# A change to a kernel

A Trainium2 kernel in raw Bass. Each change is traced through the code before it is run; then its result is given, and at the end why.

## The inputs

From the reference program:

~~~python
D_MODEL = 2048
BATCH = 1
SEQ = 256
DEPTH = 1
DEC_BATCH = 8
DEC_SEQ = 8
PAST_LEN = 2048
PAGE_SIZE = 128
N_META = 16
MIX_WIDTH = D_MODEL
GLA_WIDTH = MIX_WIDTH // 2
GLA_HEADS = 4
GLA_DV = GLA_WIDTH // GLA_HEADS
GLA_DK = GLA_DV // 2
GLA_KEY_WIDTH = GLA_HEADS * GLA_DK
GLA_RANK = 16
GLA_GATE_NORM = 16.0
GLA_CHUNK = 64
S5_WIDTH = MIX_WIDTH - GLA_WIDTH
S5_GROUP = 16
S5_GROUPS = S5_WIDTH // S5_GROUP
S5_STATE = 64
N_GROUPS = 4
EXPERTS_PER_GROUP = 8
N_EXPERTS = N_GROUPS * EXPERTS_PER_GROUP
EXPERT_HIDDEN = D_MODEL // 4
TOP_K = 2
EXPERT_BLOCK = 128
EPS = 1e-6
IN_COLS = 2 * GLA_KEY_WIDTH + 2 * GLA_WIDTH + GLA_RANK + S5_WIDTH
kernel_name = 'hymba_gla_s5_hmoe_step'
~~~

The reference program's inputs, by name, type and shape:

~~~text
x_prompt: float32 [1, 256, 2048]
x_sample: float32 [8, 8, 2048]
state_gla: float32 [1, 8, 4, 128, 256]
state_s5_re: float32 [1, 8, 64, 64]
state_s5_im: float32 [1, 8, 64, 64]
meta: float32 [16, 2048]
g_mix: float32 [1, 2048]
w_in: float32 [1, 2048, 4112]
w_gk2: float32 [1, 16, 512]
b_gk: float32 [1, 512]
g_gla: float32 [1, 4, 256]
lam_re: float32 [1, 64, 64]
lam_im: float32 [1, 64, 64]
log_dt: float32 [1, 64]
s5_b_re: float32 [1, 64, 64, 16]
s5_b_im: float32 [1, 64, 64, 16]
s5_c_re: float32 [1, 64, 16, 64]
s5_c_im: float32 [1, 64, 16, 64]
d_skip: float32 [1, 64, 16]
w_glu: float32 [1, 1024, 1024]
b_glu: float32 [1, 1024]
w_out: float32 [1, 2048, 2048]
g_ffn: float32 [1, 2048]
w_rg: float32 [1, 2048, 4]
b_rg: float32 [1, 4]
w_re: float32 [1, 4, 2048, 8]
b_re: float32 [1, 4, 8]
w_gate: float32 [1, 32, 2048, 512]
w_up: float32 [1, 32, 2048, 512]
w_down: float32 [1, 32, 512, 2048]
g_final: float32 [2048]
~~~

## The kernel

This version passes the check below. Parts that the changes do not touch are left out, as marked.

~~~python
import math
from contextlib import ExitStack
import concourse.bass as bass
from concourse import mybir
F32 = mybir.dt.float32
I32 = mybir.dt.int32
U32 = mybir.dt.uint32
BF16 = mybir.dt.bfloat16
ALU = mybir.AluOpType
ACT = mybir.ActivationFunctionType
AX = mybir.AxisListType
D = 2048
KT = D // 128
N_META, SEQ, NSEQ, DSEQ = 16, 256, 8, 8
NPRE = N_META + SEQ
NS = NSEQ * DSEQ
T = NPRE + NS
TO = SEQ + NS
# ... lines 19 to 24 left out
LC = 4
NCK, NPC, NCO, MC = T // LC, NPRE // LC, TO // LC, N_META // LC
NB = NJ // 4
CL = 32
# ... lines 29 to 33 left out
NG, EPG, NE, HID = 4, 8, 32, 512
CAP = 32
EPR = 4
SLOTS = EPR * CAP
NA = 2 * TO
NOVF = (NA - 1) // (CAP + 1)
NROUND = NE // EPR
# ... lines 41 to 50 left out
NO_ROW = 4096
# ... lines 52 to 79 left out
        self.arena, self.at, self.end = arena, start, start + size
    def take(self, *shape, parts=128):
        n = int(math.prod(shape))
        a = self.arena[0:parts, self.at:self.at + n]
        self.at += n
        assert self.at <= self.end, (self.at, self.end)
        if len(shape) == 1:
            return a
        names = "abcd"[:len(shape)]
        return a.rearrange(f"p ({' '.join(names)}) -> p {' '.join(names)}", **dict(zip(names[1:], shape[1:])))
def bc(ap, axis, n):
    shape = list(ap.shape)
    assert shape[axis] == 1
    shape[axis] = n
    return ap.broadcast_to(shape)
def build(nc, A):
    ctx = ExitStack()
    with ctx:
        def sem(name):
            return ctx.enter_context(nc.semaphore(name))
        arena = ctx.enter_context(nc.sbuf_tensor("arena", [128, ARENA], F32))
        ps = ctx.enter_context(nc.psum_tensor("ps", [128, 8, 512], F32))
        SIZE_A, SIZE_B, SIZE_C, SIZE_D = 24576, 8192, 5120, 12288
        at_b = SIZE_A
# ... lines 104 to 122 left out
        rT = ra.take(8, TO)
        aT = ra.take(T)
        at_g = ra.at
        bG = ra.take(NCH, H, CL)
        wgk = ra.take(H * DK)
        ra.take(KT * RANK)
        gmask32 = ra.take(384)
        glu_t = [Region(arena, ra.at - 384, 384).take(TO), Region(arena, at_g - T, T).take(TO)]
        xr = arena[0:XT_ROWS, at_v:at_v + 3 * D].rearrange("p (t d) -> p t d", t=3)
# ... lines 132 to 144 left out
        ring = [arena[:, at_b + 4096 * i:at_b + 4096 * (i + 1)] for i in range(2)]
        r = Region(arena, at_b, SIZE_B)
        Psel = r.take(3, SLOTS)
        slot = r.take(SLOTS)
        destf = r.take(3, 2)
        toki = r.take(3).bitcast(I32)
        rowid = r.take(1).bitcast(I32)
        fold, slotL = r.take(128), r.take(128)
        Psel2 = Region(arena, r.at, 384).take(3, SLOTS)
        hsel, gfinX = r.take(512), r.take(512)
        xrow0 = Region(arena, at_c + D, D).take(D)
        yq = Region(arena, at_c + D, 512).take(512)
        xcol, wrow, wq, rowf, rowc = r.take(1), r.take(1), r.take(1), r.take(1), r.take(1)
# ... lines 158 to 163 stand in the diff
        Hs = r.take(4, CAP)
        HT = r.take(4, CAP)
        xrow = r.take(D)
        diag = Region(arena, r.at - D, D).take(3, 4, 128)
        rt = Region(arena, at_b + SIZE_B - 1024, 1024)
        mixT = Region(arena, at_c, SIZE_C).take(16, TO)
        r = Region(arena, at_c, SIZE_C)
        Os = r.take(D)
        slotB, ewtB = r.take(2, TO), r.take(2, TO)
        Wh, Wsel = r.take(2, TO), r.take(TO)
        row_scale, tok = r.take(128), r.take(3, 2)
        r = Region(arena, at_c, 8 * TO)
# ... lines 176 to 179 left out
        r = Region(arena, at_c + 8 * TO, 8 * TO)
# ... lines 181 to 185 left out
        r = Region(arena, at_c + 8 * TO, 512)
# ... lines 187 to 193 left out
        at_z = r.at
        zT = r.take(8, TO)
        at_S = r.at
# ... lines 197 to 217 left out
        ident = r.take(128)
# ... lines 219 to 235 left out
        gT = gmix
# ... lines 237 to 359 left out
        x_turned = sem("x_turned")
        hn_stored = sem("hn_stored")
        xrow_cleared = sem("xrow_cleared")
        rows_named, row_known, rows_loaded = sem("rows_named"), sem("row_known"), sem("rows_loaded")
        xT_a, xT_b = sem("xT_a"), sem("xT_b")
# ... lines 365 to 381 left out
        rows_scaled = sem("rows_scaled")
        gfinX_loaded = sem("gfinX_loaded")
# ... lines 384 to 397 left out
        TR = [128, 128, 64]
# ... lines 399 to 410 left out
        hn_rows = nc.dram_tensor("hn_rows", (TO, D), F32, kind="Internal").ap()
# ... lines 412 to 417 left out
        def _(sp):
# ... lines 419 to 487 left out
            def expert_weights(e, first, pieces, fine=False):
                step = 1 if fine else 2
                for j in pieces[::step]:
                    if j < 8:
                        name, at = ("w_gate", "w_up")[j // 2 % 2], 2 * (j // 4) + j % 2
                        src, used = A[name][0].rearrange("e (p k) n -> e p (k n)", k=KT), 4 * (j // 4) + 2 * (j % 2) + 2
                    else:
                        src, at, used = A["w_down"][0].rearrange("e (p k) n -> e p (k n)", k=4), j - 8, j + 1
                    if not fine:
                        used += 2 if j < 8 else 1
                    if first is not None:
                        sp.wait_ge(weights_used, 12 * first + (used - 12))
# ... lines 500 to 507 left out
            def store_rows(c):
                cols = slice(256 * c, 256 * c + 256)
                sp.wait_ge(h_added, 3 * c + 2)
                sp.dma_start(hn_rows[0:SEQ, cols].rearrange("(t p) d -> p t d", p=128), hrow[:, 0:2, cols]).then_inc(hn_stored, 16)
                sp.wait_ge(h_added, 3 * c + 3)
                sp.dma_start(hn_rows[SEQ:TO, cols], hrow[0:NS, 2, cols]).then_inc(hn_stored, 16)
# ... lines 514 to 548 left out
            for t in range(3):
                sp.wait_ge(fin_ready, t + 1)
                sp.dma_start(outs[t], hn[0:TR[t], t, :]).then_inc(y_stored, 16)
            sp.wait_ge(y_scattered, 32)
        @block.gpsimd
        def _(pool):
# ... lines 555 to 563 left out
            keep(ident, [[1, 128]], 0, -1).then_inc(ident_made, 1)
# ... lines 565 to 728 left out
            gp.tensor_tensor(Wr, Wr, bc(gT2.unsqueeze(2), 2, NL), ALU.mult).then_inc(wr_ready, 1)
# ... lines 730 to 743 left out
            pool.dma_start(gT, A["g_ffn"][0].rearrange("(p k) -> p k", k=KT)).then_inc(gains_loaded, 16)
# ... lines 745 to 755 left out
            st(gp.iota(toki, pattern=[[-128, 3]], base=NO_ROW, channel_multiplier=-1))
# ... lines 757 to 762 left out
            st(gp.tensor_copy(egrp.rearrange("p (g e) -> p g e", g=NG), bc(iota32i[:, 0:NG].unsqueeze(2), 2, EPG)))
            st(gp.tensor_copy(slot, sloti))
            st(gp.tensor_copy(slotp, slotpi))
            st(gp.tensor_copy(tok[:, :, 0], toki))
            st.sync()
            pool.sem_inc(rconst, 1)
            for x in range(2):
                st(gp.tensor_tensor(fold2[:, x], ident[:, 2 * CAP * x:2 * CAP * x + CAP],
                                    ident[:, 2 * CAP * x + CAP:2 * CAP * x + 2 * CAP], ALU.add))
            st(gp.tensor_copy(slotL.rearrange("p (x s) -> p x s", x=4), bc(sloti[:, SLOTS - CAP:SLOTS].unsqueeze(1), 1, 4)))
            st(gp.tensor_scalar(slotq, slotp, float(SLOTS * (NROUND - 1)), None, ALU.add))
            st(gp.tensor_tensor(x4h, hmask, iota32[:, 0:EPR], ALU.mult))
            st.sync()
            st(gp.tensor_scalar(slotL, slotL, float(SLOTS * (NROUND - 1)), None, ALU.add))
            st(gp.tensor_tensor(fold.rearrange("p (x s) -> p x s", x=4), bc(fold2[:, 0:1], 1, 4), bc(fold2[:, 1:2], 1, 4),
# ... lines 778 to 786 left out
            pool.dma_start(gfin, A["g_final"].rearrange("(a d) -> a d", a=1).broadcast_to([128, D])).then_inc(gains_loaded, 16)
            for x in range(4):
                pool.dma_start(gfinX[CAP * x:CAP * x + CAP], A["g_final"][512 * x:512 * x + 512]
                               .rearrange("(a d) -> a d", a=1).broadcast_to([CAP, 512])).then_inc(gfinX_loaded, 16)
# ... lines 791 to 806 stand in the diff
            pool.wait_ge(rows_ready, 2)
            pool.wait_ge(y_stored, 48)
            pool.wait_ge(yq_final, 1)
            pool.indirect_dma_start(out=A["y_prompt"].rearrange("b t (x d) -> (b t x) d", x=4),
                                    out_offset=bass.IndirectOffsetOnAxis(ap=row_p, axis=0), in_=yq, in_offset=None,
                                    bounds_check=4 * SEQ - 1, oob_is_err=False).then_inc(y_scattered, 16)
            pool.indirect_dma_start(out=A["y_sample"].rearrange("b t (x d) -> (b t x) d", x=4),
                                    out_offset=bass.IndirectOffsetOnAxis(ap=row_s, axis=0), in_=yq, in_offset=None,
                                    bounds_check=4 * NS - 1, oob_is_err=False).then_inc(y_scattered, 16)
        @block.scalar
        def _(act):
# ... lines 818 to 822 left out
            act.dma_start(gmix, A["g_mix"][0].rearrange("(p k) -> p k", k=KT)).then_inc(gmix_loaded, 16)
            act.wait_ge(ident_made, 1)
            def load_table(func):
                st.sync()
                st(sc.activation(warm, ident[0:1, 0:1], func))
# ... lines 828 to 834 left out
            def square(t):
# ... lines 836 to 838 left out
                ejunk = arena[0:XT_ROWS, D * (t % 2):D * (t % 2) + D]
# ... lines 840 to 849 left out
            sc.activation(MAG4, pr(X), ACT.Exp, scale=float(LC)).then_inc(trig_ready, 1)
# ... lines 851 to 891 left out
            def read_y(c):
                act.wait_ge(h_used, c + 1)
                for q in range(4):
                    for i in range(LC):
                        at = zT[32 * q:32 * q + 32, c, i:TO:LC]
                        y = sc.activation(at, ps[32 * i:32 * i + 32, YB[c % 2], NCO * q:NCO * q + NCO], ACT.Copy)
                y.then_inc(y_read, 1)
            def evacuate(p):
# ... lines 900 to 912 left out
                elif kind in "qkv":
# ... lines 914 to 919 left out
                    if kind == "v":
                        h_, dst = i // 2, vT[:, i % 2].rearrange("p c (h i) -> p c h i", i=CL)
                    else:
                        h_, dst = i, kT
# ... lines 924 to 933 left out
                elif kind == "r":
                    sc.activation(rT[:, i, :], src[:, 0:TO], ACT.Silu).then_inc(proj_read, 1)
                else:
                    if i >= 2:
                        act.wait_ge(mix_s5, i - 1)
                    sc.activation(glu_t[i % 2], src[:, 0:TO], ACT.Sigmoid, bias=bglu[:, i:i + 1]).then_inc(proj_read, 1)
# ... lines 940 to 1012 left out
            for i in range(8):
                for t in range(3):
# ... lines 1015 to 1017 left out
                    sc.activation(hjunk[0:TR[t]], hrow[0:TR[t], t, 256 * i:256 * i + 256], ACT.Square,
                                  accum_out=ssp[0:TR[t], t, i:i + 1]).then_inc(h_ss, 1)
                for k in range(2):
                    act.wait_ge(hn_turned, 2 * i + k + 1)
                    sc.activation(hT[i % 2][:, k, :], ps[:, 2 + k, 0:TO], ACT.Copy).then_inc(hnT_ready, 1)
            act.wait_ge(logits_done, 1)
            sc.activation(logT[:, 1], ps[64:64 + NL, 7, 0:TO], ACT.Copy).then_inc(logitsT_ready, 1)
# ... lines 1025 to 1034 left out
            def expert(m, i, inputs, last=False):
# ... lines 1036 to 1045 left out
                for x in range(2):
                    sc.activation(Os[CAP * i:CAP * i + CAP, 512 * x:512 * x + 512],
                                  ps[CAP * x:CAP * x + CAP, 6 + i % 2, :], ACT.Copy).then_inc(out_a, 1)
# ... lines 1049 to 1070 left out
            def token_root(t):
# ... lines 1072 to 1075 left out
                sc.activation(ssum[0:TR[t], 8 + t:9 + t], ssum[0:TR[t], 8 + t:9 + t], ACT.Sqrt).then_inc(fin_rstd[t], 1)
# ... lines 1077 to 1094 left out
        def _(dve):
            ve = nc.vector
            st = Steps(dve, dve_steps)
            def mean(t):
                v = xss[0:XT_ROWS, t:t + 1]
                dve.wait_ge(xn_sq, t + 1)
                ve.tensor_scalar(v, v, 1.0 / D, EPS, ALU.mult, ALU.add).then_inc(xn_rstd, 1)
            def inverse(t):
                dve.wait_ge(xn_sqrt, t + 1)
                ve.reciprocal(rstd_x[0:XT_ROWS, t, :], bc(xss[0:XT_ROWS, t:t + 1], 1, 128)).then_inc(xn_rstd, 1)
            def part(n):
                t, g = n // 4, n % 4
                dve.wait_ge(xn_turned, n + 1)
                ve.tensor_tensor(xnT[:, 4 * g:4 * g + 4, XT_ROWS * t:XT_ROWS * t + XT_ROWS],
                                 ps[:, XB[n % 4], 0:4 * XT_ROWS].rearrange("p (k t) -> p k t", k=4),
                                 bc(gmix[:, 4 * g:4 * g + 4].unsqueeze(2), 2, XT_ROWS), ALU.mult).then_inc(xn_ready, 1)
            def normalise(g):
# ... lines 1112 to 1116 left out
                ve.tensor_tensor(x, x, bc(rstd_row.unsqueeze(1), 1, 4), ALU.mult).then_inc(xn_ready, 1)
            dve.wait_ge(ldt_loaded, 16)
            ve.tensor_copy(ldt_x, bc(ldt_ld.unsqueeze(2), 2, P)).then_inc(ldt_spread, 1)
# ... lines 1120 to 1197 left out
            def copy_kernel(c):
                dve.wait_ge(pad_turned, 4 + 2 * c + 1)
                ve.tensor_copy(KT_, ps[:, YB[c % 2], TO:TO + 128]).then_inc(bu_read, 1)
            def kernel_blocks(c):
# ... lines 1202 to 1215 left out
                for i in range(1, 3):
                    for i_ in range(i):
                        at = 32 * (3 - i + i_)
# ... lines 1219 to 1241 left out
            def forward(c):
# ... lines 1243 to 1252 left out
                for r_ in range(2):
                    first = P1[:, r_].rearrange("p (q m) -> p q m", q=4)[:, :, NPC:NCK:DSEQ // LC]
# ... lines 1255 to 1317 left out
            ve.tensor_tensor(bp, bc(lastp, 2, CL), bp, ALU.subtract).then_inc(gate_b, 1)
            ve.tensor_tensor(bs, bc(lasts, 2, DSEQ), bs, ALU.subtract).then_inc(gate_b, 1)
# ... lines 1320 to 1344 left out
            def add_states(c, which=None):
                sample = c >= NCP
                for s_ in which or range(SPC if sample else 1):
                    dve.wait_ge(st_done, st_count(c) + (4 * (s_ // 2) + 3 + s_ % 2 if sample else 2))
                    for h_ in range(H):
                        b_, at = state_bank(c, s_, h_)
# ... lines 1351 to 1404 left out
            ve.memset(xrow0, 0.0).then_inc(xrow_cleared, 1)
# ... lines 1406 to 1410 left out
            ve.tensor_scalar(hss[:, 0:3], hss[:, 0:3], 1.0 / D, EPS, ALU.mult, ALU.add).then_inc(h_rstd, 1)
            dve.wait_ge(logitsT_ready, 1)
            ve.tensor_tensor(logT[:, 0], logT[:, 1], ps[0:NL, 7, 0:TO], ALU.add).then_inc(logitsT_ready, 1)
            dve.wait_ge(h_rstd, 2)
            ve.reciprocal(tok[:, :, 1], hss[:, 0:3]).then_inc(h_rstd, 1)
# ... lines 1416 to 1432 left out
            ve.tensor_tensor(x4, Lg[:, :, 0:NG], bc(gmx[:, :, 0:1], 2, NG), ALU.subtract).then_inc(ex_in, 1)
# ... lines 1434 to 1450 left out
            for k in range(2):
                st(ve.tensor_tensor(M[:, :, k, :], bc(iota32.unsqueeze(1), 1, 3), bc(eid[:, :, k:k + 1], 2, NE), ALU.is_equal))
# ... lines 1453 to 1455 left out
            for t in range(3):
                st(ve.tensor_tensor(Mx[:, t], M[:, t], bc(ps[:, 4, NE * t:NE * t + NE].unsqueeze(1), 1, 2), ALU.mult))
# ... lines 1458 to 1460 left out
            st(ve.tensor_scalar(u2[2], u2[0], CAP - 0.5, None, ALU.is_ge))
            st(ve.scalar_tensor_tensor(out=u2[3], in0=eid, scalar=float(CAP), in1=u2[0], op0=ALU.mult, op1=ALU.add))
            st.sync()
            st(ve.scalar_tensor_tensor(out=u2[4], in0=u2[2], scalar=float(NO_ROW), in1=u2[3], op0=ALU.mult, op1=ALU.add))
# ... lines 1465 to 1467 left out
            for t in range(3):
                dve.wait_ge(p_half, t + 1)
                ve.scalar_tensor_tensor(out=Psel[:, t], in0=slot, scalar=u2[4][:, t, 1:2], in1=Psel2[:, t],
# ... lines 1471 to 1473 left out
            st(ve.tensor_scalar(t32[0], cnt, 1.0, 1.0 / CAP, ALU.max, ALU.mult))
            st.sync()
            st(ve.tensor_scalar(t32[1], t32[0], -(CAP + 1) / (2.0 * CAP), MAGIC, ALU.add, ALU.add))
# ... lines 1477 to 1482 left out
            st(ve.tensor_tensor(u1[2], u1[0], u1[1], ALU.mult))
            st.sync()
            st(ve.reciprocal(ewt[:, :, 0:1], u1[2]))
            st.sync()
# ... lines 1487 to 1492 stand in the diff
            st(ve.tensor_tensor(ov, ovc, ov, ALU.subtract))
            st.sync()
            for t in range(3):
                st(ve.tensor_tensor(Mx[:, t], M[:, t], bc(ov.unsqueeze(1), 1, 2), ALU.mult))
# ... lines 1497 to 1501 left out
            st(ve.tensor_scalar(u2[1], u2[1], float(NE - 1), float(CAP), ALU.add, ALU.mult))
# ... lines 1503 to 1509 left out
            st(ve.tensor_tensor(ovcmp[0:1], bc(ovc[0:1, :].unsqueeze(1), 1, EPR * NOP),
                                bc(iota32[0:1, 0:EPR * NOP].unsqueeze(2), 2, NE), ALU.is_le))
# ... lines 1512 to 1516 left out
            st(ve.tensor_scalar(ovf[0:1], ovf[0:1], float(NE - 1), None, ALU.min))
# ... lines 1518 to 1523 left out
            def to_diagonals():
                for t in range(3):
                    for k in range(4):
                        src = (destf, ewt)[k // 2][0:TR[t], t, k % 2:k % 2 + 1]
                        ve.tensor_scalar(diag[0:TR[t], t, k, 0:TR[t]], ident[0:TR[t], 0:TR[t]], src, None, ALU.mult)\
                            .then_inc(diag_ready, 1)
            def spread_copies():
                for i, dst in enumerate((slotB, ewtB)):
                    dve.wait_ge(spread_done, i + 1)
                    ve.tensor_copy(dst, ps[:, 4 + 2 * i:6 + 2 * i, 0:TO]).then_inc(spread_copied, 1)
            def way_back(m, column=slotp):
                if isinstance(m, int) and m == 0:
                    dve.wait_ge(spread_copied, 2)
                elif column is not slotp:
                    dve.wait_ge(wsel_ready, m)
                    dve.wait_ge(sc_done, 6 * m)
                else:
                    dve.wait_ge(whalf, m)
                    ve.tensor_scalar(slotp, slotp, float(SLOTS), None, ALU.add).then_inc(wstep, 1)
# ... lines 1543 to 1549 left out
            def add_part(m, i, last=False):
                t, j = i // 2, i % 2
                b_ = 2 if last and j else 4
                dve.wait_ge(sc_done, 6 * m + i + 1)
                d_ = hrow[0:TR[t], t, 1024 * j:1024 * j + 1024]
                ve.tensor_tensor(d_, d_, ps[0:TR[t], b_:b_ + 2, :].rearrange("p b c -> p (b c)"), ALU.add)\
                    .then_inc(last_added if last else sc_added, 1)
# ... lines 1557 to 1563 stand in the diff
                if back:
                    for x in range(5):
                        add_part(m - 1, x)
# ... lines 1567 to 1572 stand in the diff
                if i and inputs is not None:
                    x_parts(inputs)
# ... lines 1575 to 1580 stand in the diff
                    to_diagonals()
                elif back:
                    way_back(m, column)
                elif sel is not None and not start:
                    select(sel)
                dve.wait_ge(weights_used, 12 * (n + 1))
                if not first:
                    dve.wait_ge(sc_done, 6 * m)
                for x in range(2, 4):
                    ve.tensor_copy(Os[CAP * i:CAP * i + CAP, 512 * x:512 * x + 512],
                                   ps[CAP * x:CAP * x + CAP, 6 + i % 2, :]).then_inc(out_b, 1)
                if late:
                    spread_copies()
# ... lines 1594 to 1615 stand in the diff
            def select(m):
                dve.wait_ge(p_ready, 3 * m)
                ve.tensor_scalar(slot, slot, float(SLOTS), None, ALU.add).then_inc(p_step, 1)
                dve.wait_ge(p_step, m)
                for t in range(3):
                    ve.tensor_scalar(Psel[:, t], slot, destf[:, t, 0:1], None, ALU.is_equal).then_inc(p_half, 1)
                dve.wait_ge(p_half, 3 * m + 3)
                for t in range(3):
                    ve.scalar_tensor_tensor(out=Psel[:, t], in0=slot, scalar=destf[:, t, 1:2], in1=Psel[:, t],
# ... lines 1625 to 1631 left out
            with dve.Fori(1, NROUND - 2) as m:
# ... lines 1633 to 1636 left out
            expert(NROUND - 2, 0, None, NROUND - 1)
            for i in range(1, EPR):
                expert(NROUND - 2, i, None, None, NROUND if i == EPR - 1 else None)
            dve.wait_ge(whalf, NROUND - 1)
            st(ve.tensor_scalar(slotp, slotp, float(SLOTS), None, ALU.add))
            st.sync()
            n_over = dve.value_load(novf[0:1, 0:1], min_val=0, max_val=NOP)
            with dve.Fori(0, NOP) as o:
                with dve.If(n_over > o):
                    expert(o + (NROUND - 1), 0, o + (NROUND - 1), None, o + (NROUND + 1))
                    for i in range(1, EPR):
                        expert(o + (NROUND - 1), i, None)
                dve.nop()
            dve.wait_ge(gains_loaded, 4 * 16)
            def last_norm(t):
                rr = slice(0, TR[t])
                x_ = ssum[rr, 8 + t:9 + t]
                dve.wait_ge(fin_rstd[t], 1)
                ve.tensor_scalar(x_, x_, 1.0 / D, EPS, ALU.mult, ALU.add).then_inc(fin_ss[t], 1)
# ... lines 1656 to 1660 left out
            m_last = n_over + (NROUND - 1)
# ... lines 1662 to 1667 left out
            for t in range(3):
                ve.tensor_scalar(Psel[:, t], slotL, destf[:, t, 0:1], None, ALU.is_equal).then_inc(p_half, 1)
            dve.wait_ge(p_half, 3 * (m_last + 3))
            for t in range(3):
                ve.scalar_tensor_tensor(out=Psel[:, t], in0=slotL, scalar=destf[:, t, 1:2], in1=Psel[:, t],
# ... lines 1673 to 1676 left out
            add_part(m_last, 1, True)
            add_part(m_last, 2, True)
            last_norm(0)
            add_part(m_last, 3, True)
# ... lines 1681 to 1687 stand in the diff
            ve.tensor_tensor(rowf, rowf, xcol, ALU.add).then_inc(rowf_ready, 1)
            dve.wait_ge(rowf_ready, 2)
            ve.tensor_copy(row_p, rowf).then_inc(rows_ready, 1)
            ve.tensor_scalar(rowc, rowf, 4.0 * SEQ, 4.0 * NO_ROW, ALU.is_lt, ALU.mult).then_inc(rowf_ready, 1)
# ... lines 1692 to 1705 left out
                .then_inc(yq_ready, 1)
            dve.wait_ge(yq_folded, 1)
            ve.tensor_scalar(ssq[:, 1:2], ps[:, 1, 2:3], 1.0 / D, EPS, ALU.mult, ALU.add).then_inc(yq_root, 1)
            dve.wait_ge(yq_root, 2)
# ... lines 1710 to 1716 stand in the diff
        def _(pe):
            te = nc.tensor
            pe.wait_ge(ident_made, 1)
            pe.wait_ge(lam_loaded, 32)
            for r_ in range(2):
                te.transpose(ps[:, 4, NJ * r_:NJ * r_ + NJ], lam_ld[:, r_, :], ident[0:NJ, 0:NJ])
            pe.wait_ge(ldt_spread, 1)
            te.transpose(ps[:, 4, 2 * NJ:3 * NJ], ldt_x.rearrange("j g p -> j (g p)"), ident[0:NJ, 0:NJ]).then_inc(prm_turned, 1)
            for n in range(12):
# ... lines 1726 to 1729 left out
                for k in range(4):
                    mm = te.transpose(ps[:, XB[n % 4], XT_ROWS * k:XT_ROWS * k + XT_ROWS],
                                      xr[:, t, 4 * g + k:D:KT], ident[0:XT_ROWS, 0:XT_ROWS])
                mm.then_inc(xn_turned, 1)
            def spread_rstd():
                pe.wait_ge(xn_rstd, 6)
                for t in range(3):
                    mm = te.matmul(rstd_ps[:, XT_ROWS * t:XT_ROWS * t + XT_ROWS], rstd_x[0:XT_ROWS, t, :],
                                   ident[0:XT_ROWS, 0:XT_ROWS], start=True, stop=True)
                mm.then_inc(xn_rstd, 1)
            def turn_states():
                pe.wait_ge(prm_ready, 1)
                pe.wait_ge(vec_loaded, 80)
                te.transpose(ps[:, 4, 3 * NJ:3 * NJ + 36], vec_ld, ident[0:36, 0:36])
                te.transpose(ps[:, 4, 5 * NJ:6 * NJ], d_ld.rearrange("j i x -> j (i x)"), ident[0:NJ, 0:NJ])
                pe.wait_ge(c_loaded, 96)
                for m in range(4):
                    mm = te.transpose(ps[:, 7, 128 * m:128 * m + 128], st_ld[:, m, :], ident)
# ... lines 1748 to 1772 left out
            def s5_in(c):
# ... lines 1774 to 1776 left out
                te.transpose(ps[:, YB[c % 2], TO:TO + 128], KT_, ident).then_inc(pad_turned, 1)
# ... lines 1778 to 1844 left out
            def states(c, s_, heads):
                for h_ in heads:
                    rows = slice(CL * h_, CL * h_ + CL)
                    b_, at = state_bank(c, s_, h_)
# ... lines 1849 to 1915 left out
            for c in range(NCH - 1):
                pe.wait_ge(o_scaled, c + 1)
                for hf in range(2):
# ... lines 1919 to 1921 left out
                    te.transpose(ps[:, XB[n % 4], 0:128], o_all[:, c, 128 * hf:128 * hf + 128], ident).then_inc(o_turned, 1)
# ... lines 1923 to 1931 left out
            def turn_h(i):
# ... lines 1933 to 1942 left out
                for k in range(2):
                    te.transpose(ps[:, 2 + k, SEQ:TO], hrow[0:NS, 2, 256 * i + 128 * k:256 * i + 128 * k + 128],
                                 ident[0:NS, 0:NS]).then_inc(hn_turned, 1)
# ... lines 1946 to 1954 left out
            for i in range(8):
# ... lines 1956 to 1958 left out
                for t in range(3):
                    if t == 2 and i:
                        pe.wait_ge(h_added, 3 * i)
                    elif i >= 2:
                        pe.wait_ge(h_added, 3 * (i - 2) + t + 1)
                    for m in range(16):
# ... lines 1965 to 1967 left out
                        else:
                            for x in range(2):
                                mm = te.matmul(ps[NS * x:NS * x + NS, OB[i % 2][t], 0:128], mixT[:, m, SEQ:TO],
# ... lines 1971 to 1979 left out
            for t in range(3):
                mm = te.transpose(ps[0:TR[t], 4, NL * t:NL * t + NL], logT[:, 0, 128 * t:128 * t + TR[t]], ident[0:NL, 0:NL])
            mm.then_inc(logits_turned, 1)
            pe.wait_ge(m_ready, 1)
            for t in range(4):
                for t2 in range(min(t + 1, 3)):
                    mm = te.matmul(ps[:, 4, NE * t:NE * t + NE], (tri16 if t2 == t else ones16)[0:TR[t2]], M01[0:TR[t2], t2, :],
                                   start=(t2 == 0), stop=(t2 == min(t, 2)))
            mm.then_inc(rank_done, 1)
            def gather(m, quarters=range(4), sel=0):
                pe.wait_ge(p_ready, 3 * (sel + 1))
# ... lines 1991 to 1999 stand in the diff
                                           Psel[0:TR[t], t, :], start=(t == 0), stop=(t == 2))
                    mm.then_inc(x_turned, 1)
            def name_first_rows():
                for t in range(3):
# ... lines 2004 to 2031 stand in the diff
                for k in range(4):
                    if k >= 2:
                        pe.wait_ge(out_a, 2 * k - 2)
                        pe.wait_ge(out_b, 2 * k - 2)
                    for t in range(3):
                        mm = te.matmul(ps[:, 4 + k, 128 * t:128 * t + TR[t]], ones[0:TR[t], :],
                                       diag[0:TR[t], t, k, 0:TR[t]], start=True, stop=True)
                    if k % 2:
                        mm.then_inc(spread_done, 1)
            def add_back(m, i, last=False):
                t, j = i // 2, i % 2
                b_ = 2 if last and i % 2 else 4
                rows = slice(0, SLOTS - CAP if last else SLOTS)
# ... lines 2045 to 2051 left out
                elif not last:
                    pe.wait_ge(sc_added, 6 * m + i)
                elif i >= 2:
                    pe.wait_ge(last_added, i - 1)
                for x in range(2):
                    mm = te.matmul(ps[0:TR[t], b_ + x, :], Wsel[rows, 128 * t:128 * t + TR[t]],
                                   Os[rows, 1024 * j + 512 * x:1024 * j + 512 * x + 512], start=True, stop=True)
                mm.then_inc(sc_done, 1)
            def take_rows(m):
                pe.wait_ge(p_ready, 3 * (m + 3))
                for t in range(3):
                    te.matmul(ps[:, 1, 0:1], Psel[0:TR[t], t, :], tok[0:TR[t], t, 0:1], start=(t == 0), stop=(t == 2))
                pe.wait_ge(wrow_ready, 1)
                pe.wait_ge(rconst, 2)
                te.matmul(ps[:, 1, 1:2], fold[SLOTS - CAP:SLOTS, :], wrow[SLOTS - CAP:SLOTS], start=True, stop=True)\
                  .then_inc(rows_named, 1)
                pe.wait_ge(last_added, 6)
                for t in range(3):
                    for x in range(4):
                        mm = te.matmul(ps[CAP * x:CAP * x + CAP, 6, :], Psel[0:TR[t], t, CAP * x:CAP * x + CAP],
                                       hrow[0:TR[t], t, 512 * x:512 * x + 512], start=(t == 0), stop=(t == 2))
                mm.then_inc(hsel_done, 1)
            def expert(m, i, inputs, ahead=None, rows_of=None):
                n, first = EPR * m + i, isinstance(m, int) and m == 0
                back = i == 0 and not first
                start = first and not i
                late = first and i == 1
# ... lines 2079 to 2098 stand in the diff
                        pe.wait_ge(piece_loaded[2 * q], 16 * (n + 1))
                        pe.wait_ge(piece_loaded[2 * q + 2], 16 * (n + 1))
                    elif last or (first and i == 1):
                        pe.wait_ge(piece_loaded[2 * q - 1], 32 if last else 16)
                        pe.wait_ge(piece_loaded[2 * q + 1], 32 if last else 16)
                    for k in range(2):
                        for x in range(4):
                            up, at = x // 2, 2 * k + x % 2
                            mm = te.matmul(ps[CAP * x:CAP * x + CAP, 0, :], xT[:, 4 * q + at, CAP * i:CAP * i + CAP],
                                           wpiece[4 * (q // 2) + 2 * up + q % 2][:, HID * at:HID * at + HID],
                                           start=(q == 0 and k == 0), stop=(q == 3 and k == 1))
                        if k == 1:
                            mm.then_inc(weights_used, 2)
                        if back and q in (1, 2):
# ... lines 2113 to 2120 stand in the diff
                    turn_rows(inputs)
                if ahead is not None and not late:
                    name_rows(ahead)
                pe.wait_ge(gu_copied, n + 1)
                if start:
                    pe.wait_ge(rconst, 2)
                for k in range(4):
                    at = 256 * (i % 2) + 2 * CAP * k
                    mm = te.matmul(ps[:, 1, at:at + 2 * CAP], GUs[:, k:HID:4], fold2.rearrange("p x t -> p (x t)"),
                                   start=True, stop=True)
# ... lines 2131 to 2136 stand in the diff
                if not first or i >= 2:
                    pe.wait_ge(out_a, 2 * (n - 1))
                    pe.wait_ge(out_b, 2 * (n - 1))
                for k in range(4):
                    if k % 2 == 0:
                        pe.wait_ge(piece_loaded[8 + k], 16 * (n + 1))
                    elif last or (late and k == 3):
                        pe.wait_ge(piece_loaded[8 + k], 32 if last and k == 3 else 16)
                    for x in range(4):
                        mm = te.matmul(ps[CAP * x:CAP * x + CAP, 6 + i % 2, :], HT[:, k, :],
# ... lines 2147 to 2156 left out
            with pe.Fori(1, NROUND - 2) as m:
# ... lines 2158 to 2161 left out
            expert(NROUND - 2, 0, None, NROUND - 1)
            for i in range(1, EPR):
                expert(NROUND - 2, i, None)
            pe.wait_ge(small_done, 1)
            n_over = pe.value_load(novf[0:1, 0:1], min_val=0, max_val=NOP)
            with pe.Fori(0, NOP) as o:
                with pe.If(n_over > o):
                    expert(o + (NROUND - 1), 0, o + (NROUND - 1))
# ... lines 2170 to 2198 left out
~~~

## The check

Each version is built for the chip and then run in the instruction-level simulator with its race detector on. The run must end, and the outputs must be finite and agree with the reference within bounds. A version can fail by a data race, a semaphore race, a deadlock, NaN or inf, wrong values, a read of memory that it has not written, or a refusal by the build. The simulator fills memory that was never written with NaN and refuses most reads of bytes that still belong to an earlier tile.

## Change 1, to the kernel above

~~~diff
--- before.py
+++ after.py
@@ -158,6 +158,8 @@
         row_p, row_s = r.take(1).bitcast(I32), r.take(1).bitcast(I32)
         ssq, slotq = r.take(4), r.take(1)
         fold2, x4h = r.take(2, CAP), r.take(EPR)
+        rowid2 = r.take(1).bitcast(I32)
+        assert r.at <= at_b + D
         r = Region(arena, at_b + D, SIZE_B - D)
         xT = r.take(KT, SLOTS)
         GUs = r.take(HID)
@@ -791,16 +793,20 @@
             pool.wait_ge(xrow_cleared, 1)
             pool.wait_ge(hn_stored, 16 * 16)
             pool.wait_ge(row_known, 1)
-            pool.indirect_dma_start(out=xrow0, out_offset=None, in_=hn_rows,
-                                    in_offset=bass.IndirectOffsetOnAxis(ap=rowid, axis=0),
+            pool.indirect_dma_start(out=xrow0[0:CAP], out_offset=None, in_=hn_rows,
+                                    in_offset=bass.IndirectOffsetOnAxis(ap=rowid[0:CAP], axis=0),
                                     bounds_check=TO - 1, oob_is_err=False).then_inc(rows_loaded, 16)
+            pool.wait_ge(row_known, 2)
+            pool.indirect_dma_start(out=xrow0[CAP:SLOTS], out_offset=None, in_=hn_rows,
+                                    in_offset=bass.IndirectOffsetOnAxis(ap=rowid2[0:SLOTS - CAP], axis=0),
+                                    bounds_check=TO - 1, oob_is_err=False).then_inc(gfinX_loaded, 16)
             pool.wait_ge(spread_done, 2)
             gp.memset(xrow, 0.0).then_inc(xrow_cleared, 1)
             pool.wait_ge(xrow_cleared, 2)
             for m in range(1, NROUND):
-                pool.wait_ge(row_known, m + 1)
+                pool.wait_ge(row_known, m + 2)
                 pool.wait_ge(rows_loaded, 16 * m)
-                pool.wait_ge(x_turned, 4 * m)
+                pool.wait_ge(x_turned, 4 * m + 2)
                 pool.indirect_dma_start(out=xrow, out_offset=None, in_=hn_rows,
                                         in_offset=bass.IndirectOffsetOnAxis(ap=rowid, axis=0),
                                         bounds_check=TO - 1, oob_is_err=False).then_inc(rows_loaded, 16)
@@ -1487,6 +1493,10 @@
             st(ve.tensor_tensor(ewt[:, :, 1:2], ewt[:, :, 0:1], x1, ALU.mult))
             dve.wait_ge(rows_named, 1)
             ve.tensor_scalar(rowid, ps[:, 1, 0:1], -1.0, float(NO_ROW), ALU.mult, ALU.add).then_inc(row_known, 1)
+            dve.wait_ge(rows_named, 2)
+            ve.tensor_scalar(rowid2[0:SLOTS - CAP], ps[0:SLOTS - CAP, 6, 0:1], -1.0, float(NO_ROW), ALU.mult, ALU.add)\
+              .then_inc(row_known, 1)
+            ve.tensor_scalar(row_scale, ident, ps[:, 1, 1:2], None, ALU.mult).then_inc(rows_scaled, 1)
             st.sync()
             st(ve.tensor_tensor_scan(ovc, ones[:, 0:NE], ov, 0.0, ALU.mult, ALU.add))
             st.sync()
@@ -1557,7 +1567,10 @@
             def expert(m, i, inputs, ahead=None, sel=None, column=slotp):
                 n, first = EPR * m + i, isinstance(m, int) and m == 0
                 back, start, late = i == 0 and not first, first and not i, first and i == 1
-                if i == 0 and inputs is not None:
+                if start:
+                    first_half(0)
+                    first_half(1)
+                elif i == 0 and inputs is not None:
                     x_parts(inputs)
                     if sel is not None and not start:
                         select(sel)
@@ -1567,6 +1580,8 @@
                 dve.wait_ge(weights_used, 12 * n + 8)
                 ve.tensor_copy(GUs, ps[:, 0, :]).then_inc(gu_copied, 1)
                 if start:
+                    first_rest(0)
+                    first_rest(1)
                     select(sel)
                 elif ahead is not None and not late:
                     name_row(ahead)
@@ -1575,6 +1590,9 @@
                 dve.wait_ge(silu_ready, n + 1)
                 ve.tensor_tensor(HT, Hs, gate_up(i)[:, :, 1, :], ALU.mult)\
                     .then_inc(hid_ready, 1)
+                if start:
+                    first_rest(2)
+                    first_rest(3)
                 if back:
                     add_part(m - 1, 5)
                 if late:
@@ -1594,22 +1612,23 @@
                     name_row(ahead)
                     way_back(m, column)
             def name_row(m):
-                dve.wait_ge(rows_named, m + 1)
+                dve.wait_ge(rows_named, m + 2)
                 ve.tensor_scalar(row_scale, ident, ps[:, 3, 1:2], None, ALU.mult)
                 ve.tensor_scalar(rowid, ps[:, 3, 0:1], -1.0, float(NO_ROW), ALU.mult, ALU.add).then_inc(row_known, 1)
-            def scale_rows(i):
-                x = xrow0.rearrange("p (c k) -> p c k", k=KT)[:, :, 4 * i:4 * i + 4]
-                ve.tensor_scalar(x, x, ps[:, 1, 1:2], None, ALU.mult).then_inc(rows_scaled, 1)
+            def first_half(h_):
+                dve.wait_ge(x_turned, h_ + 1)
+                ve.tensor_tensor(xT[:, 8 * h_:8 * h_ + 8, 0:CAP], ps[:, 2 + h_, 0:8 * CAP].rearrange("p (k t) -> p k t", k=8),
+                                 bc(gT[:, 8 * h_:8 * h_ + 8].unsqueeze(2), 2, CAP), ALU.mult)\
+                  .then_inc((xT_a, xT_b)[h_], 1)
+            def first_rest(i):
+                dve.wait_ge(x_turned, i + 3)
+                ve.tensor_tensor(xT[:, 4 * i:4 * i + 4, CAP:SLOTS],
+                                 ps[:, 2 + i % 2, :].rearrange("p (k t) -> p k t", k=4)[:, :, CAP:SLOTS],
+                                 bc(gT[:, 4 * i:4 * i + 4].unsqueeze(2), 2, SLOTS - CAP), ALU.mult)\
+                  .then_inc((xT_a, xT_b)[i % 2], 1)
             def x_parts(m):
-                first = isinstance(m, int) and m == 0
-                if first:
-                    dve.wait_ge(rows_loaded, 16)
-                    scale_rows(0)
-                    scale_rows(1)
                 for i in range(4):
-                    if first and 1 <= i < 3:
-                        scale_rows(i + 1)
-                    dve.wait_ge(x_turned, 4 * m + i + 1)
+                    dve.wait_ge(x_turned, 4 * m + i + 3)
                     ve.tensor_tensor(xT[:, 4 * i:4 * i + 4], ps[:, 2 + i % 2, :].rearrange("p (k t) -> p k t", k=4),
                                      bc(gT[:, 4 * i:4 * i + 4].unsqueeze(2), 2, SLOTS), ALU.mult)\
                       .then_inc((xT_a, xT_b)[i % 2], 1)
@@ -1681,7 +1700,7 @@
             add_part(m_last, 4, True)
             last_norm(1)
             add_part(m_last, 5, True)
-            dve.wait_ge(rows_named, NROUND + 1)
+            dve.wait_ge(rows_named, NROUND + 2)
             ve.tensor_copy(wq, ps[:, 1, 1:2]).then_inc(wq_ready, 1)
             ve.tensor_scalar(rowf, ps[:, 1, 0:1], -4.0, 4.0 * NO_ROW, ALU.mult, ALU.add).then_inc(rowf_ready, 1)
             dve.wait_ge(rowf_ready, 1)
@@ -1710,7 +1729,7 @@
             ve.reciprocal(ssq[:, 2:3], ssq[:, 1:2]).then_inc(yq_root, 1)
             dve.wait_ge(yq_root, 3)
             dve.wait_ge(yq_ss, 1)
-            dve.wait_ge(gfinX_loaded, 64)
+            dve.wait_ge(gfinX_loaded, 80)
             ve.scalar_tensor_tensor(out=yq, in0=yq, scalar=ssq[:, 2:3], in1=gfinX, op0=ALU.mult, op1=ALU.mult)\
                 .then_inc(yq_final, 1)
         @block.tensor
@@ -1991,9 +2010,9 @@
                 pe.wait_ge(hn_ready, 3)
                 for i in quarters:
                     if i == 2:
-                        pe.wait_ge(xT_a, 2 * m + 1)
+                        pe.wait_ge(xT_a, 2 * m + 2)
                     if i == 3:
-                        pe.wait_ge(xT_b, 2 * m + 1)
+                        pe.wait_ge(xT_b, 2 * m + 2)
                     for k in range(4):
                         for t in range(3):
                             mm = te.matmul(ps[:, 2 + i % 2, SLOTS * k:SLOTS * (k + 1)], hn[0:TR[t], t, 4 * i + k:D:KT],
@@ -2004,28 +2023,41 @@
                     pe.wait_ge(p_ready, t + 1)
                     mm = te.matmul(ps[:, 1, 0:2], Psel[0:TR[t], t, :], tok[0:TR[t], t, :], start=(t == 0), stop=(t == 2))
                 mm.then_inc(rows_named, 1)
+                for t in range(3):
+                    mm = te.matmul(ps[0:SLOTS - CAP, 6, 0:1], Psel[0:TR[t], t, CAP:SLOTS], tok[0:TR[t], t, 0:1],
+                                   start=(t == 0), stop=(t == 2))
+                mm.then_inc(rows_named, 1)
             def name_rows(m):
                 pe.wait_ge(p_ready, 3 * (m + 1))
                 for t in range(3):
                     mm = te.matmul(ps[:, 3, 0:2], Psel[0:TR[t], t, :], tok[0:TR[t], t, :], start=(t == 0), stop=(t == 2))
                 mm.then_inc(rows_named, 1)
-            def turn_rows(m, loads=None, quarters=range(4)):
-                first = isinstance(m, int) and m == 0
-                if not first:
-                    pe.wait_ge(rows_loaded, 16 * (m + 1) if loads is None else 16 * (loads + 1))
+            def turn_first():
+                pe.wait_ge(rows_scaled, 1)
+                pe.wait_ge(rows_loaded, 16)
+                for h_ in range(2):
+                    for k in range(8):
+                        mm = te.matmul(ps[:, 2 + h_, CAP * k:CAP * (k + 1)], xrow0[0:CAP, 8 * h_ + k:D:KT], row_scale[0:CAP, 0:CAP],
+                                       start=True, stop=True)
+                    mm.then_inc(x_turned, 1)
+            def turn_rest(quarters):
                 for i in quarters:
-                    if first:
-                        pe.wait_ge(rows_scaled, i + 1)
+                    pe.wait_ge(gfinX_loaded, 80)
+                    pe.wait_ge((xT_a, xT_b)[i % 2], 1 + i // 2)
+                    for k in range(4):
+                        mm = te.matmul(ps[:, 2 + i % 2, SLOTS * k:SLOTS * (k + 1)], xrow0[:, 4 * i + k:D:KT], row_scale,
+                                       start=True, stop=True)
+                    mm.then_inc(x_turned, 1)
+            def turn_rows(m, loads=None):
+                pe.wait_ge(rows_loaded, 16 * (m + 1) if loads is None else 16 * (loads + 1))
+                for i in range(4):
                     if i == 2:
-                        pe.wait_ge(xT_a, 2 * m + 1)
+                        pe.wait_ge(xT_a, 2 * m + 2)
                     if i == 3:
-                        pe.wait_ge(xT_b, 2 * m + 1)
+                        pe.wait_ge(xT_b, 2 * m + 2)
                     for k in range(4):
-                        out = ps[:, 2 + i % 2, SLOTS * k:SLOTS * (k + 1)]
-                        if first:
-                            mm = te.transpose(out, xrow0[:, 4 * i + k:D:KT], ident)
-                        else:
-                            mm = te.matmul(out, xrow[:, 4 * i + k:D:KT], row_scale, start=True, stop=True)
+                        mm = te.matmul(ps[:, 2 + i % 2, SLOTS * k:SLOTS * (k + 1)], xrow[:, 4 * i + k:D:KT], row_scale,
+                                       start=True, stop=True)
                     mm.then_inc(x_turned, 1)
             def spread():
                 pe.wait_ge(diag_ready, 12)
@@ -2079,20 +2111,20 @@
                 last = rows_of is not None and i == EPR - 1
                 if start:
                     name_first_rows()
-                    turn_rows(0, None, range(2))
+                    turn_first()
                 else:
                     if rows_of is not None and i == 0:
                         turn_rows(m, rows_of)
                     elif i == 0 and inputs is not None:
                         gather(inputs, range(4), inputs + 1)
-                    pe.wait_ge(xT_a, 2 * m + 2)
-                    pe.wait_ge(xT_b, 2 * m + 2)
+                    pe.wait_ge(xT_a, 2 * m + 3)
+                    pe.wait_ge(xT_b, 2 * m + 3)
                 if last:
                     for x in range(4):
                         add_back(m, x, True)
                 for q in range(4):
-                    if start:
-                        pe.wait_ge((xT_a, xT_b)[q % 2], q // 2 + 1)
+                    if start and q % 2 == 0:
+                        pe.wait_ge((xT_a, xT_b)[q // 2], 1)
                     if last and q == 3:
                         take_rows(m)
                     if q % 2 == 0:
@@ -2113,8 +2145,8 @@
                             add_back(m - 1, 2 * (q - 1) + k)
                         if last and q < 2 and k == 1:
                             add_back(m, 4 + q, True)
-                    if start and q < 2:
-                        turn_rows(0, None, range(2 + q, 3 + q))
+                if start:
+                    turn_rest((0, 1))
                 if back:
                     add_back(m - 1, 4)
                 elif i and inputs is not None:
@@ -2131,6 +2163,8 @@
                 mm.then_inc(gu_turned, 1)
                 if back:
                     add_back(m - 1, 5)
+                if start:
+                    turn_rest((2, 3))
                 pe.wait_ge(hid_ready, n + 1)
                 if first and i == 2:
                     pe.wait_ge(spread_copied, 2)
~~~

### Trace

1. The hunks in order.
- Hunk 1: one new word `rowid2` in the region at `at_b`, plus `assert r.at <= at_b + D`.
- Hunk 2 (pool): the first gather is split into `xrow0[0:32]` (on `rows_loaded`) and `xrow0[32:128]` (index `rowid2[0:96]`, on `gfinX_loaded`). Loop waits become `row_known` m+2 and `x_turned` 4m+2.
- Hunk 3 (DVE): writes `rowid2` from `ps[0:96, 6, 0:1]` and `row_scale` from `ps[:, 1, 1:2]`, the latter incrementing `rows_scaled`.
- Hunks 4 to 6 (DVE `expert`): calls to `first_half(0,1)`, `first_rest(0,1)`, `first_rest(2,3)`.
- Hunk 7: `scale_rows` removed, the new helpers defined (banks 2, 3, `xT`), `rows_named` m+2, `x_turned` 4m+i+3.
- Hunks 8 and 9: `rows_named` NROUND+2, `gfinX_loaded` 80.
- Hunk 10 (PE `gather`): `xT_a`, `xT_b` 2m+2.
- Hunk 11: a second naming group into bank 6, then `turn_first`, `turn_rest`, a reduced `turn_rows`.
- Hunks 12 to 14: PE `expert` waits 2m+3, calls to the turns.

2. Space. Psel 384, slot 128, destf 6, toki 3, rowid 1, fold and slotL 256, hsel and gfinX 1024, five single words, row_p and row_s 2, ssq and slotq 5, fold2 64, x4h 4, rowid2 1. The sum is 1883 words (7532 bytes), below D = 2048 words (8192 bytes). The assert holds.

3. Counts in round 0. `x_turned`: `turn_first` gives 1, 2; `turn_rest` gives 3 to 6. Round m then gives 4m+3 to 4m+6, matching `4 * m + i + 3` (m=1: 7 to 10; m=7: 31 to 34). The pool at m=1 waits for 6, at m=2 for 10, which is the end of round 1's reads of `xrow`, at m=7 for 30. `xT_a`: `first_half(0)` 1, `first_rest(0)` 2, `first_rest(2)` 3; `xT_b` likewise reaches 3. Round m's part 0 makes 2m+2 and part 2 makes 2m+3, so both new constants agree. `rows_named` and `row_known` each gain exactly one, matching m+2 and NROUND+2.

4. Is `gfinX_loaded` ambiguous? Four loads give 64 and the new gather 16. Both printed waits ask for 80, the full total, so no partial count can meet them.

5. Is there a cycle in the start expert? PE: naming (`rows_named` 1, 2). DVE writes `rowid`, `rowid2`, `row_scale`. The pool issues both gathers. PE runs `turn_first`; DVE runs `first_half` twice; PE runs q=0..3 (q=0 needs `xT_a` 1 for k-tiles 0 to 7, q=2 needs `xT_b` 1 for 8 to 15), reaching `weights_used` 8. `turn_rest((0, 1))` waits `xT_a` 1, `xT_b` 1 and 80, none depending on later DVE work. DVE copies `GUs`, then `first_rest(0,1)`. PE waits `gu_copied` 1, folds, and `turn_rest((2, 3))` waits `xT_a` 2, `xT_b` 2, already produced. DVE computes `HT`, then `first_rest(2,3)`. No wait points forward in its own chain, so no deadlock shows.

6. Banks 2 and 3. Each overwrite by `turn_rest` waits for the DVE read of the previous contents (values 1 and 2 above), and each read waits on `x_turned`. Expert i=1 waits for `xT_a`, `xT_b` 3, so its `name_rows` into bank 3 follows `first_rest(3)`. `first_rest` writes `xT` columns 32:128 while PE reads columns 0:32: disjoint bytes.

7. Bank 6, new. The naming group has `start=(t == 0)` and writes partitions 0:96; DVE reads the same range after `rows_named` 2. The next PE write, the down-projection of i=0, follows `hid_ready` 1, later in the DVE stream. Earlier users of bank 6 are in lines left out.

8. Bank 1. PE writes it only in the first naming group; both DVE reads follow `rows_named` 1. The fold into bank 1 waits `gu_copied` 1, and `turn_first` already waited for `rows_scaled` 1, which covers the `row_scale` read. `rowid`'s read is covered through `row_known` 1, the gather and `rows_loaded` 16.

9. Who owns `row_scale` at its new early write? It lies at `at_c` + 2048 + 640 + 640 + 640 + 320 = `at_c` + 4288 to 4416. `mixT` spans `at_c` to `at_c` + 5120, so it overlaps, but the last `mixT` matmuls precede `name_first_rows` on PE, and the Trainium skill (PSUM — Partial Sum Buffer) states that matmuls complete in program order; DVE's `rows_named` wait therefore follows them. `xrow0` spans `at_c` + 2048 to 4096: it is clear of `row_scale`, `tok` and `Os`, but overlaps `slotB` (2048 to 2688), `ewtB` (to 3328), `Wh` (to 3968) and the start of `Wsel`.

10. Do `slotB` and `ewtB` overwrite `xrow0` too early? `xrow0` is now read until `turn_rest((2, 3))`, late in expert i=0. `spread_copies` runs on DVE under `late` (i=1), after `first_rest(3)` waited for `x_turned` 6, and waits on `spread_done`. `way_back(0)` waits `spread_copied` 2 before the `Wh` and `Wsel` work; those writes stand in lines left out. The printed writers come after value 6.

11. The next write of `row_scale` and `rowid`. `name_row(ahead)` is skipped at `start` and runs under `late`, after `rows_named` 3. That increment comes from PE after all `turn_rest` matmuls, which closes the overwrite of `row_scale`. The first gather's read of `rowid[0:32]` ended at `rows_loaded` 16, which PE waited for in `turn_first`. `rowid2` is written once.

12. The gathers. `row_known` 1 and 2 come from consecutive DVE instructions, each increment attached to its writer. The first gather writes partitions 0:32, the second 32:128, both after `xrow_cleared` 1. `turn_first` reads only 0:32; `turn_rest` reads all 128 after both counts. The index operand of the second gather starts at partition 0 while its output starts at 32 and spans 96 partitions; the Trainium skill does not say whether an indirect DMA restricts this. The pool's m=1 gather waits `rows_loaded` 16 before adding to it.

13. Values. Bank 6 partition p holds the sum over `Psel` column 32+p times `tok[..., 0]`, so `rowid2[p]` names slot 32+p, landing on partition 32+p. An empty slot gives 4096, out of bounds and skipped, leaving zeros times a zero scale. `row_scale` is the diagonal of rstd per slot, so each matmul transposes and scales, as `scale_rows` plus the transpose did. In `turn_first`, output column 32k of bank 2+h holds k-tile 8h+k for slots 0:32, matched by `xT[:, 8h:8h+8, 0:CAP]` and `gT[:, 8h:8h+8]`. Each matmul is its own group with `start=True`; clearing bits leaves neighbouring data intact. Contraction sizes agree at 32 and 128.

14. Legality and neighbours. The `row_scale` instruction has an SBUF tensor and a PSUM pointer scalar; `first_half` and `first_rest` take one PSUM tensor input each. The three DVE writes of hunk 3 touch different bytes. The removed DVE wait on `rows_loaded` guarded `scale_rows`; PE now carries it. `rows_scaled` has one printed increment and one printed wait.

15. Weighing. Counts agree, no printed access is unordered, and the values match. The riskiest new access is the late read of `xrow0` in `turn_rest((2, 3))` against the aliased `slotB` and `ewtB`, closed by `dve.wait_ge(x_turned, i + 3)` in `first_rest(3)` ahead of `spread_copies`. The open points are the offset gather of step 12 and bank 6's earlier users. The forecast is a pass.

Verdict before the run: it passes the check (chance of passing: 66 in 100).

### Result

The version passed the check. It also gave the right result on a Trainium2 chip.

## Why change 1 passed

A near version failed with a semaphore race:

~~~text
SemaphoreRace: PE (I-5919) waits for semaphore $215 rows_loaded >= 16, which can be met by Pool (I-935) (incremented it to 16) and also by Pool (I-939) (incremented it to 32): on hardware the wait may pass after either.
~~~

From that version to this one:

~~~diff
--- before.py
+++ after.py
@@ -800,5 +800,5 @@
             pool.indirect_dma_start(out=xrow0[CAP:SLOTS], out_offset=None, in_=hn_rows,
                                     in_offset=bass.IndirectOffsetOnAxis(ap=rowid2[0:SLOTS - CAP], axis=0),
-                                    bounds_check=TO - 1, oob_is_err=False).then_inc(rows_loaded, 16)
+                                    bounds_check=TO - 1, oob_is_err=False).then_inc(gfinX_loaded, 16)
             pool.wait_ge(spread_done, 2)
             gp.memset(xrow, 0.0).then_inc(xrow_cleared, 1)
@@ -806,5 +806,5 @@
             for m in range(1, NROUND):
                 pool.wait_ge(row_known, m + 2)
-                pool.wait_ge(rows_loaded, 16 * m + 16)
+                pool.wait_ge(rows_loaded, 16 * m)
                 pool.wait_ge(x_turned, 4 * m + 2)
                 pool.indirect_dma_start(out=xrow, out_offset=None, in_=hn_rows,
@@ -1701,5 +1701,5 @@
             last_norm(1)
             add_part(m_last, 5, True)
-            dve.wait_ge(rows_named, NROUND + 1)
+            dve.wait_ge(rows_named, NROUND + 2)
             ve.tensor_copy(wq, ps[:, 1, 1:2]).then_inc(wq_ready, 1)
             ve.tensor_scalar(rowf, ps[:, 1, 0:1], -4.0, 4.0 * NO_ROW, ALU.mult, ALU.add).then_inc(rowf_ready, 1)
@@ -1730,5 +1730,5 @@
             dve.wait_ge(yq_root, 3)
             dve.wait_ge(yq_ss, 1)
-            dve.wait_ge(gfinX_loaded, 64)
+            dve.wait_ge(gfinX_loaded, 80)
             ve.scalar_tensor_tensor(out=yq, in0=yq, scalar=ssq[:, 2:3], in1=gfinX, op0=ALU.mult, op1=ALU.mult)\
                 .then_inc(yq_final, 1)
@@ -2043,5 +2043,5 @@
             def turn_rest(quarters):
                 for i in quarters:
-                    pe.wait_ge(rows_loaded, 32)
+                    pe.wait_ge(gfinX_loaded, 80)
                     pe.wait_ge((xT_a, xT_b)[i % 2], 1 + i // 2)
                     for k in range(4):
@@ -2050,5 +2050,5 @@
                     mm.then_inc(x_turned, 1)
             def turn_rows(m, loads=None):
-                pe.wait_ge(rows_loaded, 16 * (m + 2) if loads is None else 16 * (loads + 2))
+                pe.wait_ge(rows_loaded, 16 * (m + 1) if loads is None else 16 * (loads + 1))
                 for i in range(4):
                     if i == 2:
~~~

The change puts two gathers into `xrow0` in flight together: the pool issues the second after `pool.wait_ge(row_known, 2)`, with no wait on the first one's completion. `turn_first` must know that the first, `xrow0[0:CAP]`, has landed, and asks `pe.wait_ge(rows_loaded, 16)`.

In the near version both gathers ended in `.then_inc(rows_loaded, 16)`. The message names a PE wait for `rows_loaded >= 16` (I-5919) that I-935 or I-939 can meet; in the printed code of that version the one PE wait for 16 is `turn_first`'s, and the pool's first two increments of `rows_loaded` (to 16 and to 32) are the two gathers. The rule comes from the message and from the Trainium skill (DMA: Bandwidth & Descriptors): with two DMAs in flight on one semaphore, the later one's early engine completions can fill the count before the earlier one has landed. On a chip PE could then read stale rows (not run).

This version ends the second gather with `.then_inc(gfinX_loaded, 16)`. The first gather is then the sole source of value 16 on `rows_loaded`, since the loop's m=1 gather is issued after `pool.wait_ge(rows_loaded, 16 * m)`. The borrowed semaphore carries five DMAs, 4 × 16 + 16 = 80, and both printed waits ask for 80: `pe.wait_ge(gfinX_loaded, 80)` in `turn_rest`, and the DVE wait raised from 64. A full total cannot be met by a partial set. In the original kernel one gather covered all of `xrow0`, so value 16 had one source. The diff also raises the last DVE wait on `rows_named` from `NROUND + 1` to `NROUND + 2`, for the added naming group; the message does not concern that line.

The trace in hindsight. Steps 4 and 12 decided it: the waits on `gfinX_loaded` ask for the full 80, and the m=1 gather waits for `rows_loaded` 16 before adding to it. The trace did not state outright that `turn_first`'s wait is safe because the second gather avoids `rows_loaded`.

One phrase of step 8 is false as written: PE does not write bank 1 only in the first naming group, since the fold in `expert` and `take_rows` write it later. The ordering that the step draws still holds.

Steps 7 and 10 rested on left-out lines (bank 6's earlier users, the `Wh` and `Wsel` writes); steps 6 and 11 rested on the left-out place of `name_rows` for expert i=1; step 9 did not weigh the left-out tensors of the region at `at_c + 8 * TO`, whose span covers `row_scale`; steps 4 and 14 counted printed waits alone. The race detector's pass clears these for the simulator. The doubt in step 12, an index operand from partition 0 with output from partition 32 over 96 partitions, is settled for this kernel: it built and gave the right result on the chip.

To carry over. When one DMA is split into two that are in flight together and a consumer needs the first alone, check that its wait has a single possible source: the second DMA goes on another semaphore, and a wait on a shared semaphore asks for a total that includes every increment that is ordered neither after the wait nor after the increments it counts.
